# A change to a kernel

A Trainium2 kernel in raw Bass. Each change is traced through the code before it is run; then its result is given, and at the end why.

## The inputs

From the reference program:

~~~python
D_MODEL = 1024
BATCH = 1
SEQ = 256
DEPTH = 2
HEAD_DIM = 64
A_HEADS = 4
A_QK = 2 * HEAD_DIM
A_V = 2 * HEAD_DIM
A_W = A_HEADS * A_V
B_GROUPS = ((128, 1), (512, 4), (2048, 16))
B_HEADS = 6
B_QW = len(B_GROUPS) * B_HEADS * HEAD_DIM
B_W = B_HEADS * HEAD_DIM
C_HEADS = 6
C_W = C_HEADS * HEAD_DIM
N_BRANCH = 3
BLOCK = 128
N_BUCKETS = 32
REL_MAX_DIST = 2048
N_BIAS_HEADS = 2 * A_HEADS + len(B_GROUPS) * B_HEADS
D_FF = 2816
N_EXPERTS = 8
TOP_K = 2
D_FF_EXPERT = 3584
N_DENSE = (DEPTH + 1) // 2
N_MOE = DEPTH // 2
EPS = 1e-6
IN_SIZES = (A_HEADS * A_QK, A_HEADS * A_QK, A_W, B_QW, B_QW, B_QW, C_W, C_W, C_W, C_HEADS, N_BRANCH * D_MODEL)
N_IN = sum(IN_SIZES)
kernel_name = 'hybrid_diff_dilated_fox_moe_block'
_drawn_inputs = setup_inputs
def setup_inputs(seed: int = 0) -> dict:
    key = jax.random.key(seed)
    ks = jax.random.split(key, 26)
    def nrm(k, shape, s):
        return jax.random.normal(k, shape, jnp.float32) * s
    D = D_MODEL
    return {
        'x': nrm(ks[0], (BATCH, SEQ, D), 1.0),
        'c': nrm(ks[1], (BATCH, D), 1.0),
        'norm_mix_g': 1.0 + nrm(ks[2], (DEPTH, D), 0.02),
        'norm_ffn_g': 1.0 + nrm(ks[3], (DEPTH, D), 0.02),
        'w_mod': nrm(ks[4], (DEPTH, D, 6 * D), 0.5 * D ** -0.5),
        'b_mod': nrm(ks[5], (DEPTH, 6 * D), 0.02),
        'w_in': nrm(ks[6], (DEPTH, D, N_IN), D ** -0.5),
        'b_forget': 2.0 + nrm(ks[7], (DEPTH, C_HEADS), 0.5),
        'lam_q1': nrm(ks[8], (DEPTH, HEAD_DIM), 0.1),
        'lam_k1': nrm(ks[9], (DEPTH, HEAD_DIM), 0.1),
        'lam_q2': nrm(ks[10], (DEPTH, HEAD_DIM), 0.1),
        'lam_k2': nrm(ks[11], (DEPTH, HEAD_DIM), 0.1),
        'subln_g': 1.0 + nrm(ks[12], (DEPTH, A_V), 0.02),
        'rel_bias': nrm(ks[13], (N_BUCKETS, N_BIAS_HEADS), 0.5),
        'w_br_a': nrm(ks[14], (DEPTH, A_W, D), A_W ** -0.5),
        'w_br_b': nrm(ks[15], (DEPTH, B_W, D), B_W ** -0.5),
        'w_br_c': nrm(ks[16], (DEPTH, C_W, D), C_W ** -0.5),
        'w_out': nrm(ks[17], (DEPTH, D, D), D ** -0.5),
        'w_ff_gate': nrm(ks[18], (N_DENSE, D, D_FF), D ** -0.5),
        'w_ff_up': nrm(ks[19], (N_DENSE, D, D_FF), D ** -0.5),
        'w_ff_down': nrm(ks[20], (N_DENSE, D_FF, D), D_FF ** -0.5),
        'w_router': nrm(ks[21], (N_MOE, D, N_EXPERTS), D ** -0.5),
        'w_exp_gate': nrm(ks[22], (N_MOE, N_EXPERTS, D, D_FF_EXPERT), D ** -0.5),
        'w_exp_up': nrm(ks[23], (N_MOE, N_EXPERTS, D, D_FF_EXPERT), D ** -0.5),
        'w_exp_down': nrm(ks[24], (N_MOE, N_EXPERTS, D_FF_EXPERT, D), D_FF_EXPERT ** -0.5),
        'final_norm_g': 1.0 + nrm(ks[25], (D,), 0.02),
    }
def setup_inputs(seed=0):
    import zlib
    import numpy as np
    out = dict(_drawn_inputs(seed))
    spreads = {}
    factors = {'norm_mix_g': 8.0,
     'norm_ffn_g': 3.878,
     'lam_q1': 5.398,
     'lam_k1': 4.885,
     'lam_q2': 4.981,
     'lam_k2': 5.284,
     'subln_g': 8.0,
     'final_norm_g': 2.809}
    for name, (base, spread) in spreads.items():
        noise = np.random.default_rng([zlib.crc32(name.encode()), seed]).standard_normal(out[name].shape)
        drawn = base * np.exp(spread * noise) if base else spread * noise
        out[name] = __import__('jax').numpy.asarray(drawn.astype(out[name].dtype))
    for name, factor in factors.items():
        out[name] = (out[name] * factor).astype(out[name].dtype)
    return out
~~~

## The kernel

This version passes the check below. Parts that the changes do not touch are left out, as marked.

~~~python
import math
from contextlib import ExitStack
import concourse.bass as bass
import numpy as np
from concourse import mybir
F32 = mybir.dt.float32
F32R = mybir.dt.float32r
I32 = mybir.dt.int32
U32 = mybir.dt.uint32
ALU = mybir.AluOpType
ACT = mybir.ActivationFunctionType
AX_X = mybir.AxisListType.X
P = 128
S = 256
NT = S // P
D = 1024
KB = D // P
DEPTH = 2
HD = 64
A_HEADS, B_HEADS, C_HEADS, GROUPS = 4, 6, 6, ((128, 1), (512, 4), (2048, 16))
# ... lines 21 to 29 left out
N_IN = GC + 3 * D
N_BUCKETS, REL_MAX_DIST = 32, 2048
N_BIAS = 2 * A_HEADS + G * B_HEADS
D_FF = 2816
NE, FE = 8, 3584
EPS = 1e-6
# ... lines 36 to 40 left out
CH = 512
# ... lines 42 to 47 left out
def shape_tables():
# ... lines 49 to 57 left out
    for g, (window, dil) in enumerate(GROUPS):
        r = slice(2 * A_HEADS + g * B_HEADS, 2 * A_HEADS + (g + 1) * B_HEADS)
        sees[r] &= ((dist % dil == 0) & (dist <= window))[None]
    return onehot, np.where(sees, 0.0, BLOCKED).astype(np.float32)
class Unit:
    def __init__(self, src, shape, mod=None):
        self.src, self.shape, self.mod = src, shape, mod
def mixer_ops(l, w):
# ... lines 66 to 68 left out
    def qk(pair):
        if pair < 4:
            cols = [QA + P * pair, KA + P * pair]
        elif pair < 7:
# ... lines 73 to 76 left out
        return [("qk", Unit(w_in[:, :, c:c + P], (KB, P)), dict(pair=pair, j=(j % half) + 3 * (j // half)))
                for j, c in enumerate(cols)]
    def wide(kind, view, kbs, c0, width, **args):
        ops = []
        for k0 in range(0, kbs, 2):
            nk = min(2, kbs - k0)
            ops.append((kind, Unit(view[:, k0:k0 + nk, c0:c0 + width], (nk, width)),
                        dict(k0=k0, first=k0 == 0, last=k0 + nk == kbs, width=width, **args)))
        return ops
    va = wide("v", w_in, KB, VA, A_W, dst=0)
    vb = [o for c in range(0, G * B_W, 512)
          for o in wide("v", w_in, KB, VB + c, min(512, G * B_W - c), dst=A_W + c)]
    vc = wide("v", w_in, KB, VC, C_W, dst=A_W + G * B_W)
    def merge(b, n):
        gate = wide("gate", w_in, KB, GC + b * D + n * 512, 512, b=b, n=n)
        lift = wide("lift", w_br[b], (4, 3, 3)[b], n * 512, 512, b=b, n=n)
        return gate + lift
    fills = [[] for _ in range(20)]
    for t, f in ((0, qk(1) + vb[:5]), (2, vb[5:8] + qk(2) + vb[8:10]), (4, vb[10:] + qk(3) + vc[:3]),
                 (6, vc[3:] + qk(4)), (8, qk(5)), (10, qk(6) + merge(0, 0)[:1]), (12, merge(0, 0)[1:] + qk(7)),
                 (14, qk(8) + merge(0, 1)), (16, qk(9) + merge(1, 0)), (18, merge(1, 1))):
        fills[t], fills[t + 1] = f[:(len(f) + 1) // 2], f[(len(f) + 1) // 2:]
    ops = [("forget", None, {})] + qk(0) + [("cumsum", None, {})] + va
    if l == 0:
        ops = ops[:2] + [o for i, u in enumerate(ops[2:]) for o in [u] + [("flip", None, dict(n=n)) for n in
               range(i * FLIPS // len(ops[2:]), (i + 1) * FLIPS // len(ops[2:]))]]
    for t in range(20):
        f = fills[t]
        cut = max(1, len(f) - 1)
        ops += [("scores", None, dict(t=t))]
        ops += f[:1] + [("weigh", None, dict(t=t))]
        if t:
# ... lines 109 to 118 stand in the diff
    mods = [(l, 1), (l, 2)] + [(l + 1, 0)] * (l + 1 < DEPTH)
    todo = [o for (ml, part) in mods for o in mod_ops(ml, part, w)]
    woven, done = [("gain", None, dict(src="norm_ffn_g", l=l))], 0
    if l + 1 < DEPTH:
        todo.insert(len(todo) - 8, ("gain", None, dict(src="norm_mix_g", l=l + 1)))
    last = max(i for i, o in enumerate(ops) if o[0] == "turn_merged") - 8
    spare = [{"qk": 0, "v": 3, "gate": 3, "lift": 3, "scores": 2, "values": 2}.get(o[0], 0) for o in ops[:last]]
    for i, o in enumerate(ops):
# ... lines 127 to 132 left out
    if l + 1 == DEPTH:
        woven.append(("gain", None, dict(src="final_norm_g", l=0)))
    return woven
def mod_ops(l, part, w):
    view = w["w_mod"][l].rearrange("(kb p) n -> p kb n", p=P)
    ops = []
    for kb in range(KB):
        for half in range(2):
            c0 = part * 2048 + half * UM
            ops.append(("mod", Unit(view[:, kb:kb + 1, c0:c0 + UM], (1, UM), mod=(l, part, kb, half)), {}))
    return ops + [("mod_sum", None, dict(l=l, part=part, n=n)) for n in range(4)]
class Plan:
    def __init__(self, w):
# ... lines 146 to 160 left out
        self.tasks = self.scores = 0
        start = mod_ops(0, 0, w)
        self.segment("start", start[:8] + [("gain", None, dict(src="norm_mix_g", l=0))] + start[8:12] +
# ... lines 164 to 179 left out
    def segment(self, name, ops):
        out = []
        for kind, unit, a in ops:
            a = dict(a)
# ... lines 184 to 191 left out
            elif kind in ("v", "gate", "lift", "out"):
                a["uses"] = tuple(self.bank)
                if a["last"]:
# ... lines 195 to 197 left out
                    if kind == "v":
                        self.v_ready[sum(a["dst"] >= e for e in (A_W, A_W + G * B_W))] = tuple(self.bank)
# ... lines 200 to 248 left out
        for kind, unit, _ in [(None, None, None)] + out:
# ... lines 250 to 265 left out
    return sum(u.mod is None for u in units[:at])
def trunk(nc, x_in, c, norm_mix_g, norm_ffn_g, w_mod, b_mod, w_in, b_forget, lam_q1, lam_k1, lam_q2, lam_k2,
# ... lines 268 to 285 left out
    with ExitStack() as ctx:
        at = [nc.sbuf_base // 32 * 32 + 32]
        def place(name, shape, dt=F32, where=None):
            size = 4 * int(np.prod(shape[1:]))
            size = (size + 31) // 32 * 32
# ... lines 291 to 310 left out
        subg = place("subg", [P, DEPTH, 2 * HD])
# ... lines 312 to 318 left out
        stat = place("stat", [P, 64])
# ... lines 320 to 339 left out
        o_tok = place("o_tok", [P, 2, P])
# ... lines 341 to 366 left out
        hl = eplace("hl", [P, NT, D], F32R)
        y_hi = eplace("y_hi", [P, D], F32R)
        y_lo = eplace("y_lo", [P, D], F32R)
# ... lines 370 to 385 left out
        flag = eplace("flag", [P, 1], I32)
# ... lines 387 to 390 left out
        kept = nc.dram_tensor("bias_of_a", [P, 2 * A_HEADS, S], F32, kind="Internal").ap()
        bias_flat = bias[:].rearrange("p m k -> p (m k)")
        def sem(name):
            return ctx.enter_context(nc.semaphore(name))
# ... lines 395 to 432 left out
        ht_low = sem("ht_low")
# ... lines 434 to 443 left out
        probs_turned = sem("probs_turned")
        pt_low = sem("pt_low")
        pt_up = sem("pt_up")
# ... lines 447 to 452 stand in the diff
        d_silu = sem("d_silu")
        d_tile0 = sem("d_tile0")
        d_prod = sem("d_prod")
# ... lines 456 to 495 left out
        tasks = [(p, i) for p in range(10) for i in range(NT)]
# ... lines 497 to 503 left out
        SQ, RS, DEN, NMAX, SS, SR, COEF, RDENS = 0, 2, 4, 6, 8, 10, 14, (12, 24)
        SH1, A1, G1, SH2, A2, G2 = [mod[:, k // 2, (k % 2) * D:(k % 2 + 1) * D] for k in range(6)]
        def maps(pair):
            return 3 if 4 <= pair < 7 else 1
        def bias_of(pair, half):
            if pair < 4:
                return 2 * pair + half
# ... lines 511 to 516 stand in the diff
            else:
                engine.wait_ge(units_done, unit.split + 1)
        def unit_view(ring, slot, u):
            n, width = u.shape
            return ring[:, slot, 0:n * width].rearrange("p (k n) -> p k n", k=n)
# ... lines 522 to 526 left out
        def expert_src(e, c, j):
            one = bass.ds(e, 1)
            if j < 8:
                view = (w_exp_gate, w_exp_up)[j // 4][0].rearrange("e (kb p) n -> e p kb n", p=P)
                src = view[one, :, 2 * (j % 4):2 * (j % 4) + 2, bass.ds(c * CH, CH)]
            else:
                view = w_exp_down[0].rearrange("e (fb p) n -> e p fb n", p=P)
                src = view[one, :, bass.ds((c - 1) * 4 + j - 8, 1), :]
            return src.rearrange("a p k n -> p (a k) n")
# ... lines 536 to 539 left out
        def _(sp):
            def load_segment(name):
                for kind, u, a, _ in plan.segments[name][1]:
                    if kind == "x":
                        sp.dma_start(x[:], x_in[0].rearrange("(i p) d -> p i d", p=P)).then_inc(x_landed, 16)
                    elif kind == "gain":
                        if a["used"] is not None:
                            sp.wait_ge(misc_read, a["used"])
                        src = gains[a["src"]]
                        src = src[a["l"]] if a["src"] != "final_norm_g" else src
                        sp.dma_start(gain[:], src.partition_broadcast(P)).then_inc(gain_landed, 16)
                    elif u is not None:
                        if u.waits is not None:
                            sp.wait_ge(low_done if u.waits[0] == "split" else mod_used, u.waits[1] + 1)
                        sp.dma_start(unit_view(raw, u.raw, u), u.src).then_inc(raw_landed[u.raw], 16)
            def dense(k, src, nk, it=0):
                slot, _, _, s = dense_slots(k)
                sp.wait_ge(low_done, it * 6 + s - R + 1)
                sp.dma_start(raw[:, slot, :].rearrange("p (k n) -> p k n", k=nk), src)\
                    .then_inc(raw_landed[slot], 16)
            sp.wait_ge(part0_cleared, 1)
            sp.dma_start(mod[0:1, 0, :], b_mod[0:1, 0:2 * D]).then_inc(mod_start[0][0], 16)
# ... lines 562 to 576 left out
            sp.wait_ge(values_done, len(tasks) * DEPTH)
# ... lines 578 to 585 left out
            def expert(e, base):
                first = isinstance(e, int) and base == 0
                for j in range(8):
                    expert_unit(e, 0, j, base)
                if first:
                    for j in range(12):
                        expert_unit(e, 1, j, base)
                with sp.Fori(1 + first, NC) as c:
# ... lines 594 to 609 left out
        def _(pool):
            g = nc.gpsimd
            g.memset(rel[:], 0.0).then_inc(rel_cleared, 1)
            def mod_begin(l, part, n):
                g.memset(mod[:, part, :], 0.0).then_inc(mod_zero, 1)
                pool.wait_ge(mod_zero, n + 1)
                pool.dma_start(mod[0:1, part, :], b_mod[l:l + 1, part * 2 * D:(part + 1) * 2 * D])\
# ... lines 617 to 628 left out
            g.affine_select(out=neg_ident[:], in_=neg_ident[:], compare_op=ALU.not_equal, fill=-1.0, base=0,
                            pattern=[[-1, 8]], channel_multiplier=1).then_inc(consts_made, 1)
            g.affine_select(out=tri[:], in_=tri[:], compare_op=ALU.is_ge, fill=0.0, base=0,
# ... lines 632 to 637 stand in the diff
                    mod_begin(1, 0, 2)
                else:
# ... lines 640 to 645 stand in the diff
                   allow_small_or_imprecise_dtypes=True).then_inc(e_consts, 1)
            g.memset(pick_t[:].bitcast(F32), 0.0).then_inc(e_consts, 1)
            g.memset(table[:], 0.0).then_inc(e_consts, 1)
            g.memset(moe[:], 0.0).then_inc(e_consts, 1)
        @block.scalar
        def _(act):
# ... lines 652 to 658 left out
            def squares(n):
                for i in range(NT):
# ... lines 661 to 664 left out
                    A(htok[:, i, :], x[:, i, :], ACT.Square, accum_out=stat[:, SQ + i:SQ + i + 1]).then_inc(sq_done, 1)
            loads = [
                (subg[:, 0, :], subln_g[0].partition_broadcast(P)),
                (subg[:, 1, :], subln_g[1].partition_broadcast(P)),
# ... lines 669 to 683 left out
            with nc.allow_non_contiguous_dma(reason="a few small parameters"):
                for dst, src in loads:
                    act.dma_start(dst, src).then_inc(consts_landed, 16)
# ... lines 687 to 696 left out
            for kind, _, a, _ in plan.segments["start"][1]:
# ... lines 698 to 702 left out
            act.dma_start(bias[:, 0:2 * A_HEADS, :], toeplitz(0, 2 * A_HEADS)).then_inc(bias_landed, 16)
            for gr in range(G):
                r = 2 * A_HEADS
# ... lines 706 to 719 left out
            def mixer(l):
                first, ops = plan.segments[f"mix{l}"]
                for u in first:
                    if u.mod is None:
                        high(u)
                for kind, unit, a, ahead in ops:
# ... lines 726 to 729 left out
                    if kind == "qk":
                        b, j, pair = a["bank"], a["j"], a["pair"]
                        if pair >= 2:
                            act.wait_ge(scores_done, len(tasks) * l + 2 * (pair - 1))
# ... lines 734 to 741 left out
                    elif kind == "flip":
# ... lines 743 to 746 left out
                        if n == FLIPS - 1:
                            act.wait_ge(flip_read, FLIPS)
                            act.dma_start(kept, bias[:, 0:2 * A_HEADS, :]).then_inc(bias_kept, 16)
# ... lines 750 to 764 left out
                    elif kind == "scores":
                        pair, i = tasks[a["t"]]
                        for half in range(2):
                            act.wait_ge(biased, 2 * a["n"] + half + 1)
                            view = by_map(prob[:, half], maps(pair), i)
                            A(view, view, ACT.Exp, scale=-1.0, bias=stat[:, NMAX + half:NMAX + half + 1],
                              accum_out=stat[:, DEN + half:DEN + half + 1]).then_inc(exp_done, 1)
                    elif kind == "turn_probs":
# ... lines 773 to 776 left out
                        width = maps(pair) * (i + 1) * P
                        A(prob_t[:, 0, 0:width], flat_scores(0)[:, 0:width], copy).then_inc(pt_low, 1)
                    elif kind == "turn_out":
                        _, i = tasks[a["t"]]
# ... lines 781 to 869 left out
            for n, k in ((0, 0), (1, 2)):
# ... lines 871 to 873 left out
                if n:
                    act.dma_start(bias[:, 0:2 * A_HEADS, :], kept).then_inc(bias_back, 16)
# ... lines 876 to 891 left out
            for i in range(NT):
                A(moe[:, i, :], x[:, i, :], ACT.Square, accum_out=stat[:, SQ + i:SQ + i + 1]).then_inc(final_sq, 1)
        @block.tensor
        def _(pe):
            mm = pe.matmul
            def product(dst, lhs, rhs, start, stop):
                mm(dst, lhs[0], rhs[0], start=start, stop=False)
                mm(dst, lhs[0], rhs[1], start=False, stop=False)
                return mm(dst, lhs[1], rhs[0], start=False, stop=stop)
# ... lines 901 to 903 left out
            def turn(k, src):
                for n in range(4):
# ... lines 906 to 908 left out
                    elif half == 0:
                        pe.wait_ge(merged_done, 12 * (k // 3) + 11 + i)
                    for j in range(4):
                        kb = 4 * half + j
                        last = pe.transpose(ps[:, 2 + n, j * P:(j + 1) * P], src[:, i, kb * P:(kb + 1) * P], ident[:])
# ... lines 914 to 920 stand in the diff
                        wh, wl = unit_view(w_hi, unit.hl, unit), unit_view(w_lo, unit.hl, unit)
                    if kind == "qk":
                        b = a["bank"]
# ... lines 924 to 929 left out
                    elif kind in ("v", "gate", "lift", "out"):
                        off, hi, lo = 0, ht_hi, ht_lo
                        if kind == "lift":
                            off, hi, lo = (0, 4, 7)[a["b"]], ot_hi, ot_lo
# ... lines 934 to 943 stand in the diff
                                tok = slice(i * P, (i + 1) * P)
                                last = product(ps[:, i, 0:width],
                                               (hi[:, off + a["k0"] + k, tok], lo[:, off + a["k0"] + k, tok]),
                                               (wh[:, k, :], wl[:, k, :]), a["first"] and k == 0,
                                               a["last"] and k == nk - 1)
                            if a["last"] and i == 0:
                                last.then_inc(tile0_done, 1)
                        last.then_inc(units_done, 1)
                    elif kind == "forget":
# ... lines 953 to 958 stand in the diff
                                               (wf_hi[:, l, kb, :], wf_lo[:, l, kb, :]), kb == 0, kb == KB - 1)
                        last.then_inc(forget_mm, 1)
                    elif kind == "cumsum":
# ... lines 962 to 966 left out
                    elif kind == "mod_sum":
                        sum_part(a)
                    elif kind == "flip":
# ... lines 970 to 977 left out
                    elif kind == "scores":
                        pair, i = tasks[a["t"]]
# ... lines 980 to 991 left out
                        K = (i + 1) * P
                        for half in range(2):
                            rows = slice(HD * half, HD * (half + 1))
                            for m in range(n):
                                dst = flat_scores(half)[:, m * S:m * S + K]
                                last = mm(dst, qkt[rows, pair % 2, m, i * P:(i + 1) * P],
                                          qkt[rows, pair % 2, 3 + m, 0:K], start=True, stop=pair < 7)
                        if pair >= 7:
                            for half in range(2):
                                h = 2 * (pair - 7) + half
                                dst = flat_scores(half)[:, 0:K]
                                mm(dst, ft[:, i * P:(i + 1) * P], ident[0:C_HEADS, h:h + 1].to_broadcast([C_HEADS, K]),
                                   start=False, stop=False)
                                last = mm(dst, neg_ident[0:C_HEADS, h:h + 1].to_broadcast([C_HEADS, P]), ft[:, 0:K],
                                          start=False, stop=True)
                        last.then_inc(scores_done, 1)
                    elif kind == "turn_probs":
                        pair, i = tasks[a["t"]]
# ... lines 1010 to 1020 left out
                    elif kind == "values":
                        pair, i = tasks[a["t"]]
# ... lines 1023 to 1028 left out
                        if a["n"]:
                            pe.wait_ge(o_ready, a["n"])
                        for half in range(1 + (pair >= 4)):
                            width = P if pair < 4 else HD
                            dst = ps[:, 6, half * HD:half * HD + width]
                            steps = [(m, kb) for m in range(n) for kb in range(i + 1)]
                            for s_, (m, kb) in enumerate(steps):
                                if pair < 4:
                                    col = P * pair
                                elif pair < 7:
                                    col = A_W + m * B_W + HD * (2 * (pair - 4) + half)
                                else:
                                    col = A_W + G * B_W + HD * (2 * (pair - 7) + half)
                                at_ = (m * (i + 1) + kb) * P
                                last = mm(dst, prob_t[:, half, at_:at_ + P], vals[:, kb, col:col + width],
                                          start=s_ == 0, stop=s_ == len(steps) - 1)
                        last.then_inc(values_done, 1)
                    elif kind == "turn_out":
                        pe.wait_ge(misc_read, a["misc"])
                        pe.wait_ge(o_ready, a["n"] + 1)
                        pe.transpose(ps[:, 7, 0:P], o_tok[:, a["t"] % 2, :], ident[:]).then_inc(out_turned, 1)
                    elif kind == "turn_merged":
# ... lines 1051 to 1058 left out
            def dense():
                pe.wait_ge(ht_low, 12)
                for n in range(4):
                    mm(ps[:, n, :], zero_r[:], ht_hi[:, 0:2, :].rearrange("p k t -> p (k t)"), start=True, stop=False)
                def up(k, f, it=0):
                    for j in range(2):
                        _, hl, _, s = dense_slots(k + j)
# ... lines 1066 to 1073 left out
                def down(k, f, it=0, stop=False):
                    _, hl, _, s = dense_slots(k)
# ... lines 1076 to 1094 left out
                    up(5, 2, it)
                    down(7, 1, it)
                k = 2 + 6 * DENSE_LOOPS
                up(k, FB - 1)
# ... lines 1099 to 1106 stand in the diff
                                       (wr_hi[:, kb, :], wr_lo[:, kb, :]), kb == 0, kb == KB - 1)
                last.then_inc(router_mm, 1)
                pe.wait_ge(member_done, 1)
                for i in range(NT):
# ... lines 1111 to 1116 left out
            def experts(n):
# ... lines 1118 to 1145 left out
                def gather(count):
                    pe.wait_ge(e_pick, count)
                    for part, src, banks in ((0, hh, (5, 6)), (1, hl, (7, 0))):
                        for kb in range(KB):
                            for i in range(NT):
                                last = mm(ps[:, banks[kb // 4], (kb % 4) * P:(kb % 4 + 1) * P],
                                          src[:, i, kb * P:(kb + 1) * P], pick[:, i, :], start=i == 0, stop=i == NT - 1)
# ... lines 1153 to 1195 left out
            for kind, unit, a, _ in plan.segments["start"][1]:
# ... lines 1197 to 1212 left out
        def _(dve):
            V = nc.vector
            STT, TT, TS = V.scalar_tensor_tensor, V.tensor_tensor, V.tensor_scalar
            count = [0]
            def step(ins):
# ... lines 1218 to 1237 stand in the diff
                for i in range(NT):
                    for half in range(2):
                        c_ = slice(half * 512, (half + 1) * 512)
                        step(STT(htok[:, i, c_], x[:, i, c_], stat[:, RS + i:RS + i + 1], a_[:, c_], ALU.mult,
                                 ALU.mult))
                        TT(htok[:, i, c_], htok[:, i, c_], b_[:, c_], ALU.add).then_inc(h_ready, 1)
            def turn_low(k, scale=1.0):
                for n in range(4):
# ... lines 1246 to 1248 left out
                    STT(ht_lo[at_], ps[:, 2 + n, :].rearrange("p (k t) -> p k t", k=4), scale,
                        ht_hi[at_].bitcast(F32), ALU.mult, ALU.subtract).then_inc(ht_low, 1)
            def use(u):
                if u.mod is None:
                    dve.wait_ge(high_done, u.split + 1)
                    TT(unit_view(w_lo, u.hl, u), unit_view(raw, u.raw, u), unit_view(w_hi, u.hl, u).bitcast(F32),
# ... lines 1255 to 1263 left out
                STT(acc, raw[:, u.raw, :], cs[:, kb:kb + 1], acc, ALU.mult, ALU.add).then_inc(mod_used, 1)
            def scale_part(a):
                n = a["n"]
                if not plain_part(a["part"], n):
                    dve.wait_ge(gain_landed, 16 * (2 * a["l"] + (a["part"] == 2) + 1))
                    dve.wait_ge(mod_mm, a["nth"] + 1)
                    STT(mod[:, a["part"], n * 512:(n + 1) * 512], ps[:, a["odd_bank"], :], 1.0,
                        gain[:, (n % 2) * 512:(n % 2 + 1) * 512], ALU.add, ALU.mult).then_inc(misc_read, 1)
            def mixer(l):
                first, ops = plan.segments[f"mix{l}"]
                for u in first:
                    use(u)
                for kind, unit, a, ahead in ops:
# ... lines 1277 to 1279 left out
                    if kind == "forget":
                        dve.wait_ge(forget_mm, l + 1)
                        for i in range(NT):
                            z = TT(lf_t[:, 0, i, :], ps[:, 7, 8 * i:8 * i + C_HEADS], bf[:, l, :], ALU.add)
                            z.then_inc(misc_read, 1) if i == NT - 1 else step(z)
                        dve.wait_ge(misc_read, a["misc"] + 1)
                        STT(lf_t[:, 1], lf_t[:, 0], -1.0, lf_t[:, 0], ALU.mult, ALU.max).then_inc(forget_pre, 1)
                        dve.wait_ge(forget_ln, l + 1)
                        STT(lf[:], lf_t[:, 0], 0.0, lf_t[:, 2], ALU.min, ALU.subtract).then_inc(forget_log, 1)
                    elif kind == "mod_sum":
                        scale_part(a)
                    elif kind == "scores":
                        pair, i = tasks[a["t"]]
# ... lines 1293 to 1298 left out
                        for half in range(2):
                            r = bias_of(pair, half)
                            V.tensor_tensor_reduce(by_map(prob[:, half], n, i), by_map(flat_scores(half), n, i),
                                                   bias[:, r:r + n, P * (1 - i):S], -1.0, 3e38, ALU.add, ALU.min,
                                                   stat[:, NMAX + half:NMAX + half + 1]).then_inc(biased, 1)
                    elif kind == "weigh":
                        pair, i = tasks[a["t"]]
                        RDEN = RDENS[a["t"] % 2]
                        dve.wait_ge(exp_done, 2 * a["n"] + 2)
                        step(V.reciprocal(stat[:, RDEN:RDEN + 2], stat[:, DEN:DEN + 2]))
                        if pair < 4:
                            step(STT(stat[:, COEF:COEF + 1], stat[:, DEN:DEN + 1], stat[:, RDEN + 1:RDEN + 2],
                                     neg_lam[:, l:l + 1], ALU.mult, ALU.mult))
                            K = (i + 1) * P
                            STT(prob[:, 0, 0:K], prob[:, 1, 0:K], stat[:, COEF:COEF + 1], prob[:, 0, 0:K],
                                ALU.mult, ALU.add).then_inc(diff_done, 1)
                    elif kind == "turn_probs":
                        pair, i = tasks[a["t"]]
                        if pair >= 4:
# ... lines 1318 to 1320 left out
                            width = maps(pair) * (i + 1) * P
                            V.tensor_copy(prob_t[:, 1, 0:width], flat_scores(1)[:, 0:width]).then_inc(pt_up, 1)
                    elif kind == "finish":
                        pair, i = tasks[a["t"]]
                        RDEN = RDENS[a["t"] % 2]
                        o = o_tok[:, a["t"] % 2, :]
                        dve.wait_ge(values_done, a["n"] + 1)
                        if pair < 4:
# ... lines 1329 to 1342 stand in the diff
                        at_ = (slice(None), a["t"] // 2, slice(i * P, (i + 1) * P))
                        TT(ot_lo[at_], ps[:, 7, 0:P], ot_hi[at_].bitcast(F32), ALU.subtract).then_inc(misc_read, 1)
                    elif kind == "lift" and a["last"]:
                        for i in range(NT):
# ... lines 1347 to 1349 left out
                            if a["b"] == 0:
                                STT(merged[:, i, cols], tanh_g[:, i, :], 1.0, ps[:, i, :], ALU.add, ALU.mult)\
                                    .then_inc(bank_read[i], 1)
                                dve.wait_ge(bank_read[i], a["uses"][i] + 1)
                                V.memset(stat[:, 41:42], 0.0).then_inc(merged_done, 1)
                            else:
                                STT(lifted[:], tanh_g[:, i, :], 1.0, ps[:, i, :], ALU.add, ALU.mult)\
                                    .then_inc(bank_read[i], 1)
                                dve.wait_ge(bank_read[i], a["uses"][i] + 1)
                                TT(merged[:, i, cols], merged[:, i, cols], lifted[:], ALU.add).then_inc(merged_done, 1)
                                dve.wait_ge(merged_done, 12 * l + 4 * a["b"] + 2 * a["n"] + i + 1)
                    elif kind == "turn_merged":
                        turn_low(1 + 3 * l, 0.5)
                    elif kind == "out" and a["last"]:
                        dve.wait_ge(misc_read, plan.part_ready[l, 1])
                        for i in range(NT):
                            tile_done(dve, i, unit, a)
                            cols = slice(a["n"] * 512, (a["n"] + 1) * 512)
                            TT(lifted[:], ps[:, i, :], G1[:, cols], ALU.mult).then_inc(bank_read[i], 1)
                            dve.wait_ge(bank_read[i], a["uses"][i] + 1)
                            ins = TT(x[:, i, cols], x[:, i, cols], lifted[:], ALU.add)
                            if a["n"] == 0:
                                step(ins)
                            else:
                                ins.then_inc(x_ready, 1)
# ... lines 1375 to 1377 left out
            def dense():
                def low(k, it=0):
                    slot, hl, _, s = dense_slots(k)
                    dve.wait_ge(high_done, it * 6 + s + 1)
                    TT(w_lo[:, hl, :], raw[:, slot, :], w_hi[:, hl, :].bitcast(F32), ALU.subtract).then_inc(low_done, 1)
                def block_(f, k, it=0, more=True):
# ... lines 1384 to 1388 left out
                    TT(act_t[:, b, :], silu_g[:, b, :], ps[:, 6 + b, 0:S], ALU.mult).then_inc(d_prod, 1)
# ... lines 1390 to 1392 left out
                    TT(act_lo[:, b, :], act_t[:, b, :], act_hi[:, b, :].bitcast(F32), ALU.subtract).then_inc(d_low, 1)
# ... lines 1394 to 1402 left out
                for i in range(NT):
# ... lines 1404 to 1407 left out
                    for n in range(2):
                        cols = slice(n * 512, (n + 1) * 512)
                        step(TT(upd[:], ps[:, 2 * i + n, :], G2[:, cols], ALU.mult))
                        ins = TT(x[:, i, cols], x[:, i, cols], upd[:], ALU.add)
                        if n == 0:
                            step(ins)
                        else:
                            ins.then_inc(x_ready, 1)
                            dve.wait_ge(x_ready, 2 + i + 1)
            def routing():
# ... lines 1418 to 1420 left out
                step(V.tensor_copy(L, ps[:, 7, 0:NT * NE].rearrange("p (i e) -> p i e", i=NT)))
# ... lines 1422 to 1425 left out
                TT(route[:, 0, :, 0:1], top_v[:, :, 1:2], top_v[:, :, 0:1], ALU.subtract).then_inc(route_exp_in, 1)
# ... lines 1427 to 1437 left out
                V.tensor_copy(route[:, 4], table[:, 1, :, 1:NE + 1]).then_inc(member_done, 1)
# ... lines 1439 to 1443 left out
                TS(flag[:], flag_f[:], float(P), None, ALU.is_gt).then_inc(flag_done, 1)
            def experts(n):
# ... lines 1446 to 1455 left out
                def gathered_low(count):
                    dve.wait_ge(e_xhigh, count)
                    V.tensor_copy(xg_lo[:, 0:4, :], ps[:, 7, :].rearrange("p (k t) -> p k t", k=4)).then_inc(e_xlow_a, 1)
                    V.tensor_copy(xg_lo[:, 4:8, :], ps[:, 0, :].rearrange("p (k t) -> p k t", k=4)).then_inc(e_xlow, 1)
                def pick_for(e):
                    for i in range(NT):
                        ins = TS(pick[:, i, :], iota_s[:, n, :], table[:, 0, i, bass.ds(e + 1, 1)],
                                 table[:, 1, i, bass.ds(e + 1, 1)], ALU.is_equal, ALU.mult)
                        if i == NT - 1:
                            ins.then_inc(e_pick, 1)
                        else:
                            ins.then_inc(e_pick_a, 1)
# ... lines 1468 to 1471 left out
                def add_back(e, count):
                    for i in range(NT):
                        for h in range(2):
# ... lines 1475 to 1477 left out
                            STT(moe[:, i, cols], ps[:, BACK[k], :], table[:, 2, i, bass.ds(e, 1)], moe[:, i, cols],
                                ALU.mult, ALU.add).then_inc(e_back_read, 1)
                def prod(count):
                    dve.wait_ge(e_silu, count)
                    TT(h_e[:], silu_e[:], ps[:, 1, :], ALU.mult).then_inc(e_prod, 1)
# ... lines 1483 to 1511 left out
                dve.wait_ge(ht_low, 24)
                V.memset(ps[:, 3:5, :], 0.0).then_inc(y_cleared, 1)
# ... lines 1514 to 1527 left out
            def small_parameters():
                dve.wait_ge(consts_landed, 16 * N_LOADS)
                dve.wait_ge(bias_prod, 1)
                TT(vec[:], ps[0:N_BIAS + 1, 7, 0:NJ], block_sb[:], ALU.add).then_inc(misc_read, 1)
                for l in range(DEPTH):
                    for k in range(2):
                        V.tensor_tensor_reduce(lam_junk[:], lamv[:, l, 2 * k, :], lamv[:, l, 2 * k + 1, :], 1.0, 0.0,
                                               ALU.mult, ALU.add, lam_s[:, l, k:k + 1]).then_inc(lam_sum, 1)
                        dve.wait_ge(lam_sum, 2 * l + k + 1)
                    step(TS(subg[:, l, :], subg[:, l, :], 1.0 - lam_init(l), None, ALU.mult))
                dve.wait_ge(consts_split_hi, 2)
                TT(wf_lo[:], wf[:], wf_hi[:].bitcast(F32), ALU.subtract).then_inc(consts_split_lo, 1)
                TT(wr_lo[:], wr[:], wr_hi[:].bitcast(F32), ALU.subtract).then_inc(consts_split_lo, 1)
                dve.wait_ge(lam_exp, 1)
                for l in range(DEPTH):
                    step(TT(neg_lam[:, l:l + 1], lam_s[:, l, 3:4], lam_s[:, l, 2:3], ALU.subtract))
                    step(TS(neg_lam[:, l:l + 1], neg_lam[:, l:l + 1], -lam_init(l), None, ALU.add))
            V.memset(mod[:, 0, :], 0.0).then_inc(part0_cleared, 1)
            dve.wait_ge(cs_ready, 1)
            first, ops = plan.segments["start"]
            units = first + [u for *_, ahead in ops for u in ahead]
# ... lines 1549 to 1554 left out
            for kind, unit, a, ahead in ops:
# ... lines 1556 to 1572 left out
            TT(hl[:], htok[:], hh[:].bitcast(F32), ALU.subtract).then_inc(hl_done, 1)
# ... lines 1574 to 1576 left out
            with dve.If(more > 0):
                experts(1)
            for i in range(NT):
                step(TT(moe[:, i, :], moe[:, i, :], G2, ALU.mult))
# ... lines 1581 to 1587 stand in the diff
                ins.then_inc(out_ready, 1) if i == NT - 1 else step(ins)
_INS = ["x", "c", "norm_mix_g", "norm_ffn_g", "w_mod", "b_mod", "w_in", "b_forget", "lam_q1", "lam_k1", "lam_q2",
        "lam_k2", "subln_g", "rel_bias", "w_br_a", "w_br_b", "w_br_c", "w_out", "w_ff_gate", "w_ff_up",
        "w_ff_down", "w_router", "w_exp_gate", "w_exp_up", "w_exp_down", "final_norm_g"]
def kernel(**inputs):
# ... lines 1593 to 1599 left out
    out = nc.dram_tensor("out_0", (1, S, D), F32, kind="ExternalOutput").ap()
# ... lines 1601 to 1603 left out
~~~

## The check

Each version is built for the chip and then run in the instruction-level simulator with its race detector on. The run must end, and the outputs must be finite and agree with the reference within bounds. A version can fail by a data race, a semaphore race, a deadlock, NaN or inf, wrong values, a read of memory that it has not written, or a refusal by the build. The simulator fills memory that was never written with NaN and refuses most reads of bytes that still belong to an earlier tile.

## Change 1, to the kernel above

~~~diff
--- before.py
+++ after.py
@@ -109,10 +109,10 @@
             ops += [("finish", None, dict(t=t - 1))]
         ops += f[1:cut] + [("turn_probs", None, dict(t=t))] + f[cut:]
         if t:
-            ops += [("turn_out", None, dict(t=t - 1))]
+            ops += [("norm_out", None, dict(t=t - 1)), ("turn_out", None, dict(t=t - 1))]
         ops += [("values", None, dict(t=t))]
-    ops += [("finish", None, dict(t=19)), ("turn_out", None, dict(t=19))]
-    ops += merge(2, 0) + merge(2, 1)
+    final = merge(2, 0) + merge(2, 1)
+    ops += final[:1] + [("finish", None, dict(t=19)), ("turn_out", None, dict(t=19))] + final[1:]
     ops += [("turn_merged", None, {})]
     for n in range(2):
         ops += wide("out", w_out, KB, n * 512, 512, n=n)
@@ -447,6 +447,8 @@
         values_done = sem("values_done")
         o_ready = sem("o_ready")
         sub_sum = sem("sub_sum")
+        sub_rstd = sem("sub_rstd")
+        pool_step = sem("pool_step")
         out_turned = sem("out_turned")
         ot_high = sem("ot_high")
         x_ready = sem("x_ready")
@@ -511,6 +513,20 @@
             if pair < 7:
                 return 2 * A_HEADS + 3 * (2 * (pair - 4) + half)
             return N_BIAS
+        def rstd(E, step, dst, src, tmp, width, size):
+            y, s_ = stat[:, dst:dst + width], stat[:, src:src + width]
+            a_, t = stat[:, tmp:tmp + width], stat[:, tmp + 2:tmp + 2 + width]
+            step(E.tensor_scalar(a_, s_, 1.0 / size, EPS, ALU.mult, ALU.add))
+            step(E.tensor_scalar(y.bitcast(I32), a_.bitcast(I32), -0.5, float(0x5F3759DF), ALU.mult, ALU.add))
+            step(E.tensor_scalar(a_, a_, -0.5, None, ALU.mult))
+            for _ in range(3):
+                if width == 1:
+                    step(E.tensor_scalar(t, y, y, a_, ALU.mult, ALU.mult))
+                    step(E.tensor_scalar(y, t, 1.5, y, ALU.add, ALU.mult))
+                else:
+                    step(E.tensor_tensor(t, y, y, ALU.mult))
+                    step(E.tensor_tensor(t, t, a_, ALU.mult))
+                    step(E.scalar_tensor_tensor(y, t, 1.5, y, ALU.add, ALU.mult))
         def tile_done(engine, i, unit, a):
             if i == 0:
                 engine.wait_ge(tile0_done, a["group"])
@@ -632,6 +648,11 @@
                             pattern=[[-P, NT], [1, S]], channel_multiplier=-1).then_inc(consts_made, 1)
             mod_begin(0, 1, 0)
             mod_begin(0, 2, 1)
+            steps = [0]
+            def step(ins):
+                steps[0] += 1
+                ins.then_inc(pool_step, 1)
+                pool.wait_ge(pool_step, steps[0])
             for l in range(DEPTH):
                 if l == 0:
                     pool.wait_ge(h_ready, 4)
@@ -640,6 +661,10 @@
                     pool.wait_ge(x_ready, 4)
                     mod_begin(1, 1, 3)
                     mod_begin(1, 2, 4)
+                for t in range(2 * A_HEADS):
+                    pool.wait_ge(sub_sum, 8 * l + t + 1)
+                    rstd(g, step, SR, SS, 26, 1, 2 * HD)
+                    g.tensor_copy(stat[:, SR:SR + 1], stat[:, SR:SR + 1]).then_inc(sub_rstd, 1)
             pool.wait_ge(hl_done, 1)
             pool.wait_ge(turned, 24)
             g.iota(iota_s[:], pattern=[[P, 2], [1, P]], base=0, channel_multiplier=0,
@@ -914,7 +939,6 @@
                     last.then_inc(turned, 1)
             def mixer(l):
                 _, ops = plan.segments[f"mix{l}"]
-                pe.wait_ge(ht_low, 4 * (3 * l + 1))
                 for kind, unit, a, _ in ops:
                     if unit is not None and unit.mod is None:
                         pe.wait_ge(low_done, unit.split + 1)
@@ -934,10 +958,10 @@
                         if a["first"]:
                             if kind == "lift":
                                 pe.wait_ge(misc_read, a["outs"])
-                            if kind == "out" and a["n"] == 0:
-                                pe.wait_ge(ht_low, 4 * (3 * l + 2))
                         nk, width = unit.shape
                         for i in range(NT):
+                            if kind == "out" and a["n"] == 0 and a["first"]:
+                                pe.wait_ge(ht_low, 4 * (3 * l + 1) + 2 * (i + 1))
                             if a["first"] and a["uses"][i]:
                                 pe.wait_ge(bank_read[i], a["uses"][i])
                             for k in range(nk):
@@ -953,6 +977,7 @@
                         pe.wait_ge(misc_read, a["misc"])
                         pe.wait_ge(consts_split_lo, 2)
                         for i in range(NT):
+                            pe.wait_ge(ht_low, 12 * l + 2 * (i + 1))
                             for kb in range(KB):
                                 tok = slice(i * P, (i + 1) * P)
                                 last = product(ps[:, 7, 8 * i:8 * i + C_HEADS], (ht_hi[:, kb, tok], ht_lo[:, kb, tok]),
@@ -1099,8 +1124,8 @@
                 down(k + 2, FB - 2)
                 down(k + 3, FB - 1, stop=True)
             def router():
-                pe.wait_ge(ht_low, 24)
                 for i in range(NT):
+                    pe.wait_ge(ht_low, 20 + 2 * (i + 1))
                     for kb in range(KB):
                         tok = slice(i * P, (i + 1) * P)
                         last = product(ps[:, 7, NE * i:NE * (i + 1)], (ht_hi[:, kb, tok], ht_lo[:, kb, tok]),
@@ -1218,20 +1243,9 @@
                 count[0] += 1
                 ins.then_inc(dve_step, 1)
                 dve.wait_ge(dve_step, count[0])
-            def rstd(dst, src, width, size):
-                y, s_ = stat[:, dst:dst + width], stat[:, src:src + width]
-                a_, t = stat[:, 20:20 + width], stat[:, 22:22 + width]
-                step(TS(a_, s_, 1.0 / size, EPS, ALU.mult, ALU.add))
-                step(TS(t.bitcast(I32), a_.bitcast(I32), 1, None, ALU.logical_shift_right))
-                step(TS(y.bitcast(I32), t.bitcast(I32), -1.0, float(0x5F3759DF), ALU.mult, ALU.add))
-                step(TS(a_, a_, -0.5, None, ALU.mult))
-                for _ in range(3):
-                    step(TT(t, y, y, ALU.mult))
-                    step(TT(t, t, a_, ALU.mult))
-                    step(STT(y, t, 1.5, y, ALU.add, ALU.mult))
             def norm_factor(n):
                 dve.wait_ge(sq_done, 2 * n + 2)
-                rstd(RS, SQ, NT, D)
+                rstd(V, step, RS, SQ, 20, NT, D)
             def modulate(n, a_, b_):
                 if n:
                     norm_factor(n)
@@ -1329,14 +1343,15 @@
                             step(TS(o, ps[:, 6, 0:P], stat[:, RDEN:RDEN + 1], None, ALU.mult))
                             V.tensor_tensor_reduce(o_tok[:, (a["t"] + 1) % 2, :], o, o, 1.0, 0.0, ALU.mult, ALU.add,
                                                    stat[:, SS:SS + 1]).then_inc(sub_sum, 1)
-                            dve.wait_ge(sub_sum, 8 * l + a["t"] + 1)
-                            rstd(SR, SS, 1, 2 * HD)
-                            STT(o, o, stat[:, SR:SR + 1], subg[:, l, :], ALU.mult, ALU.mult).then_inc(o_ready, 1)
                         else:
                             for half in range(2):
                                 cols = slice(half * HD, (half + 1) * HD)
                                 ins = TS(o[:, cols], ps[:, 6, cols], stat[:, RDEN + half:RDEN + half + 1], None, ALU.mult)
                                 ins.then_inc(o_ready, 1) if half else step(ins)
+                    elif kind == "norm_out" and tasks[a["t"]][0] < 4:
+                        o = o_tok[:, a["t"] % 2, :]
+                        dve.wait_ge(sub_rstd, 8 * l + a["t"] + 1)
+                        STT(o, o, stat[:, SR:SR + 1], subg[:, l, :], ALU.mult, ALU.mult).then_inc(o_ready, 1)
                     elif kind == "turn_out":
                         _, i = tasks[a["t"]]
                         dve.wait_ge(ot_high, a["n"] + 1)
@@ -1581,7 +1596,7 @@
                 ins = TT(x[:, i, :], x[:, i, :], moe[:, i, :], ALU.add)
                 ins.then_inc(h_final, 1) if i == NT - 1 else step(ins)
             dve.wait_ge(final_sq, 2)
-            rstd(RS, SQ, NT, D)
+            rstd(V, step, RS, SQ, 20, NT, D)
             dve.wait_ge(gain_landed, 16 * 5)
             for i in range(NT):
                 ins = STT(x[:, i, :], x[:, i, :], stat[:, RS + i:RS + i + 1], gain[:], ALU.mult, ALU.mult)
~~~

### Trace

1. The diff, hunk by hunk.
 - Op list: a `norm_out` op goes before each `turn_out` in the loop over t, and the first gate unit of `merge(2, 0)` moves ahead of `finish`/`turn_out` of t=19.
 - Semaphores: `sub_rstd` and `pool_step` are new.
 - `rstd` becomes shared, takes an engine and a temp column, fuses the shift into a multiply by -0.5, and has a width-1 form.
 - GPSIMD: a `step` helper and eight `rstd` runs per layer on `stat` columns 8, 10, 26, 28.
 - PE: the `ht_low` wait at mixer start goes; `forget`, `out` and `router` wait per tile.
 - DVE: local `rstd` goes, `finish` loses its norm, and `norm_out` does the scaling of `o_tok`.
 - The final norm calls the shared `rstd`.

2. Op order for a middle trip, t=3: `scores 3`, one fill, `weigh 3`, `finish 2`, fills, `turn_probs 3`, fills, `norm_out 2`, `turn_out 2`, `values 3`; then trip 4 has `finish 3`. Each `norm_out` thus lies between its own `finish` and the next. t=19 has no `norm_out`, but `tasks[19]` is pair 9 and the new branch needs pair < 4. `norm_out` uses only `a["t"]`, so no count from the plan is needed. The branches of `Plan.segment` are largely left out; how they treat an unfamiliar kind is not printed.

3. The moved gate unit. Does it need something from `turn_out 19`? A gate multiplies `ht_hi`/`ht_lo`, ready since `forget`, into banks `ps[:, i, ...]`, 0 and 1. `values 19` sits in bank 6 and the turn in bank 7. `merge(0, 0)[:1]` was already separated from its rest in the fills. Unit order is the same, so the rings see the same sequence. `lift`, which waits `misc_read` for `a["outs"]`, remains after `turn_out 19`. Closed by the bank numbers and that order.

4. Arithmetic of the new `rstd`. With a = s/size + EPS, the integer view of a is positive, around 1e9. `-0.5` times it plus `float(0x5F3759DF)` is again near 1e9, inside int32. The Trainium skill says DVE computes in fp32 and integers are exact only below 2^24; the error of some tens of units is tiny beside a 23-bit mantissa guess, and three Newton rounds follow. Removing the floor of the shift changes less than one unit.
 Then a_ = -a/2. Width 1: t = (y·y)·a_, y = (t + 1.5)·y, which is y(1.5 - a y²/2). The width-2 form is the old one. Both pointer scalars are fp32 `[P, 1]`, so they share a dtype. The value is right.

5. Columns. For width 1, a_ is 26 and t is 28; SS is 8, SR is 10. Named neighbours are DEN 4-5, NMAX 6-7, RDENS 12-13 and 24-25, COEF 14, DVE temps 20-23, and 41. None overlaps, and `stat` has 64 columns. Uses of 26 or 28 in left-out lines are not visible. All operands are SBUF, which GPSIMD may access; no PSUM operand appears.

6. GPSIMD against itself. Does a chained op read before the previous one landed? Every op in `rstd` goes through `step`: `ins.then_inc(pool_step, 1)` then `pool.wait_ge(pool_step, steps[0])`. Per task that is 3 + 6 = 9 increments, 144 over both layers, from one incrementer. The trailing `tensor_copy` on SR follows a waited step, and its own completion raises `sub_rstd`. The Trainium skill requires a wait between Pool instructions only where a different core wrote the data; here even same-partition chains have one.

7. The handshake, first trip, l=0, t=0. DVE `finish 0`: `step(TS(o, ...))`, then the reduce writes SS and raises `sub_sum` to 1. Pool waits for 1, reads SS, writes SR, raises `sub_rstd` to 1. DVE `norm_out 0` waits for 1, then STT rewrites `o` and raises `o_ready`. The reduce's read of `o` is complete before that through `sub_sum` and `sub_rstd`.
 Trip t=7: counts 8 and 8. Layer 1, t=0: 9 and 9. Eight tasks of pair < 4 per layer match `range(2 * A_HEADS)`.

8. Reuse of SS and SR. Could `finish 1` overwrite SS while Pool reads it? DVE passed `sub_rstd >= 1` first, after Pool's waited steps. Could Pool write SR for t=1 while STT of t=0 reads it? After `norm_out 0` DVE executes `turn_out 0`, which waits `ot_high`; that high copy needs the PE transpose, which waits `o_ready, a["n"] + 1`, raised by that STT. Only later does DVE issue the reduce that raises `sub_sum` to 2. Closed on completion, not mere issue order. The same chain protects the junk output in `o_tok[:, (a["t"] + 1) % 2, :]`.

9. Is `o_ready` still sufficient for bank 6? `values t` waits `o_ready` for its count. The bank is read by `TS(o, ps[:, 6, 0:P], ...)` in `finish t-1`, earlier than the STT that now raises it. Later signal, still safe. PE reaches `values t` after `turn_out t-1`, which already awaits the same count, so no new cycle arises.

10. Can Pool be too late, or block? For l=0 it waits `h_ready, 4` (modulate gives 2×2), before the mixer, then starts `mod_begin(1, 0, 2)`, then the eight trips. These need only DVE `finish`. For l=1 it waits `x_ready, 4`: two from layer 0's `out`, two from dense, all before mixer 1. The two `mod_begin` calls come before the loop, so modulation units woven into mixer 1 are not behind it. Afterwards come `hl_done` and `turned, 24`, both later than mixer 1. DVE between `finish` and `norm_out` runs fills and `turn_probs`, for which PE needs no `o_ready`. No deadlock.

11. The removed PE wait was 4(3l+1) = 12l+4. `forget` is first in `ops`, only `gain` precedes it, and modulation sums come after sixteen modulation units. Its two waits are 12l+2 and 12l+4. Before the second it writes only bank 7, still guarded by `misc_read`, while the turn's remaining tiles are in banks 4 and 5 (`2 + n`). Every later op follows the full count.

12. `out`: 12l+6 for tile 0, 12l+8 for tile 1; the old total was 12l+8. It writes banks 0 and 1, under `bank_read`. `router`: 22 and 24, writing bank 7; the old total was 24, and DVE's earlier reads of bank 7 precede its `ht_low` work.

13. Does count 2(i+1) mean tile i? That requires the quarter order to be tile-major. The lines unpacking n are left out. `modulate` raises `h_ready` over i then half, and `turn` waits for merged tile i as `11 + i`, which the DVE loop reaches tile by tile. This agrees with tile-major order; a half-major turn would let tile 0 read an unwritten half, but nothing printed indicates it. `ht_lo` is computed from `ht_hi`, so the low count covers both.

14. Weighing. No fault appears in the printed lines. The riskiest new access is Pool's rewrite of SR beside DVE's read, closed by `turn_out` waiting on `ot_high` before the next `sub_sum`. Remaining doubt lies in the quarter order, hidden `stat` columns and acceptance of the int32 `tensor_scalar` on GPSIMD. The forecast is that it passes.

Verdict before the run: it passes the check (chance of passing: 85 in 100).

### Result

The version passed the check.

## Why change 1 passed

A near version was refused by the build:

~~~text
ValueError: I-1460: Engine Pool is invalid for TensorScalarPtr instruction. Must be DVE. A scalar_tensor_tensor runs only on the Vector engine (DVE), and the compiler refuses the program. Use nc.vector.scalar_tensor_tensor
  line 1612, in kernel: trunk(nc, *args, out)
  line 621, in trunk: @block.gpsimd
  line 662, in _: rstd(g, step, SR, SS, 26, 1, 2 * HD)
  line 525, in rstd: step(E.scalar_tensor_tensor(y, t, 1.5, y, ALU.add, ALU.mult))
~~~

From that version to this one:

~~~diff
--- before.py
+++ after.py
@@ -521,7 +521,11 @@
             step(E.tensor_scalar(a_, a_, -0.5, None, ALU.mult))
             for _ in range(3):
-                step(E.tensor_tensor(t, y, y, ALU.mult))
-                step(E.tensor_tensor(t, t, a_, ALU.mult))
-                step(E.scalar_tensor_tensor(y, t, 1.5, y, ALU.add, ALU.mult))
+                if width == 1:
+                    step(E.tensor_scalar(t, y, y, a_, ALU.mult, ALU.mult))
+                    step(E.tensor_scalar(y, t, 1.5, y, ALU.add, ALU.mult))
+                else:
+                    step(E.tensor_tensor(t, y, y, ALU.mult))
+                    step(E.tensor_tensor(t, t, a_, ALU.mult))
+                    step(E.scalar_tensor_tensor(y, t, 1.5, y, ALU.add, ALU.mult))
         def tile_done(engine, i, unit, a):
             if i == 0:
~~~

The place most likely to break is the engine choice. The norm's `rstd` now runs on GPSIMD with `rstd(g, step, SR, SS, 26, 1, 2 * HD)`. The near version sent `E.scalar_tensor_tensor(y, t, 1.5, y, ALU.add, ALU.mult)` there with `E` as `g`, and the build refused it: "Engine Pool is invalid for TensorScalarPtr instruction. Must be DVE." That rule comes from the message.

The `if width == 1:` branch keeps that call off GPSIMD. With one column, `y` and `a_` are `[P, 1]` operands, so `step(E.tensor_scalar(t, y, y, a_, ALU.mult, ALU.mult))` gives y·y·a_ and the next line gives (t + 1.5)·y. The `else` branch keeps `scalar_tensor_tensor` for width `NT`, and both of those calls pass `V`.

Ordering holds as well. Each GPSIMD step waits on `pool_step`, `sub_sum` hands SS over, and `sub_rstd` hands SR back. Before the next `sub_sum`, DVE waits `ot_high` in `turn_out`; the transpose on that path waits `o_ready`, which the STT reading SR raises. The `ot_high` increment itself is left out, so that link is likely rather than printed.

On a chip. No chip run of this version is shown, and a pass in the simulator leaves that open.

The trace in hindsight. The forecast was right. Steps 6 to 8 carry the ordering. Step 4 checks the width-1 arithmetic and step 5 checks memory, but the trace never says that `scalar_tensor_tensor` is barred from GPSIMD, which is what the branch is for; step 14 only doubts the int32 `tensor_scalar`.

Step 11 leaves "only `gain` precedes it" unproved: ops are woven with modulation units, and the weaving lines are left out.

Step 13 rested on left-out lines for the quarter order, step 8 on the unseen `ot_high` increment, step 2 on unseen `Plan.segment` branches. The pass settles, for the check, the int32 operand, the `stat` columns and the quarter order.

To carry over. When a helper moves from the Vector engine to GPSIMD, check each instruction it issues for legality there, `scalar_tensor_tensor` first, and check which branch the width selects for each engine.
